# A change to a kernel

A Trainium2 kernel in raw Bass. Each change is traced through the code before it is run; then its result is given, and at the end why.

## The inputs

From the reference program:

~~~python
D_MODEL = 1024
BATCH = 1
SEQ = 1024
DEPTH = 1
DEC_BATCH = 8
DEC_SEQ = 1
PAST_LEN = 8192
PAGE_SIZE = 128
LRU_W = D_MODEL
LRU_HEADS = 16
LRU_BLOCK = LRU_W // LRU_HEADS
LRU_C = 8.0
CONV_W = 4
SSD_INNER = D_MODEL
SSD_HEADS = 16
SSD_HEAD_DIM = SSD_INNER // SSD_HEADS
SSD_GROUPS = 2
SSD_STATE = 128
SSD_CHUNK = 128
SSD_CONV_DIM = SSD_INNER + 2 * SSD_GROUPS * SSD_STATE
MIX_W = LRU_W + SSD_INNER
IN_COLS = 2 * LRU_W + SSD_INNER + SSD_CONV_DIM + SSD_HEADS
SPLITS = (LRU_W, 2 * LRU_W, 2 * LRU_W + SSD_INNER, 2 * LRU_W + SSD_INNER + SSD_CONV_DIM)
N_EXPERT_GROUPS = 4
EXPERTS_PER_GROUP = 8
N_EXPERTS = N_EXPERT_GROUPS * EXPERTS_PER_GROUP
TOP_K = 2
D_FF_EXPERT = D_MODEL // 2
MOE_BLOCK = 128
N_MOD = 6
LN_EPS = 1e-5
RMS_EPS = 1e-6
kernel_name = 'hymba_rglru_ssd_hmoe_step'
~~~

The reference program's inputs, by name, type and shape:

~~~text
x_prompt: float32 [1, 1024, 1024]
x_sample: float32 [8, 1, 1024]
c_prompt: float32 [1, 1024]
c_sample: float32 [8, 1024]
state_lru_conv: float32 [1, 8, 3, 1024]
state_lru_h: float32 [1, 8, 1024]
state_ssd_conv: float32 [1, 8, 3, 1536]
state_ssd: float32 [1, 8, 16, 64, 128]
w_ada: float32 [1, 1024, 6144]
b_ada: float32 [1, 6144]
w_in: float32 [1, 1024, 4624]
lru_conv_w: float32 [1, 4, 1024]
lru_conv_b: float32 [1, 1024]
lru_wa: float32 [1, 16, 64, 64]
lru_ba: float32 [1, 16, 64]
lru_wx: float32 [1, 16, 64, 64]
lru_bx: float32 [1, 16, 64]
lru_lambda: float32 [1, 1024]
lru_norm_g: float32 [1, 1024]
ssd_conv_w: float32 [1, 4, 1536]
ssd_conv_b: float32 [1, 1536]
ssd_dt_bias: float32 [1, 16]
ssd_a_log: float32 [1, 16]
ssd_d: float32 [1, 16]
ssd_norm_g: float32 [1, 1024]
w_out: float32 [1, 2048, 1024]
ln1_g: float32 [1, 1024]
ln1_b: float32 [1, 1024]
w_rg: float32 [1, 1024, 4]
b_rg: float32 [1, 4]
w_re: float32 [1, 1024, 32]
b_re: float32 [1, 32]
w_gate: float32 [1, 32, 1024, 512]
w_up: float32 [1, 32, 1024, 512]
w_down: float32 [1, 32, 512, 1024]
ln2_g: float32 [1, 1024]
ln2_b: float32 [1, 1024]
~~~

## The kernel

This version passes the check below. Parts that the changes do not touch are left out, as marked.

~~~python
from contextlib import ExitStack
import numpy as np
import concourse.bass as bass
from concourse import mybir
F32 = mybir.dt.float32
F32R = mybir.dt.float32r
I32 = mybir.dt.int32
U32 = mybir.dt.uint32
ALU = mybir.AluOpType
ACT = mybir.ActivationFunctionType
AX = mybir.AxisListType
P = 128
D = 1024
KT = D // P
SEQ = 1024
NT = SEQ // P
DEC = 8
CONV = 4
HEADS = 16
# ... lines 20 to 29 left out
CAP = 32
NOV = 64
# ... lines 32 to 37 stand in the diff
RMS_EPS = 1e-6
LRU_C = 8.0
class Chain:
    def __init__(self, eng, sem, base=0):
        self.eng, self.sem, self.base, self.n = eng, sem, base, 0
# ... lines 43 to 46 left out
def build_step(nc, x_prompt, x_sample, c_prompt, c_sample, state_lru_conv, state_lru_h, state_ssd_conv,
# ... lines 48 to 55 left out
    def dram(name, shape, dt=F32):
        return nc.dram_tensor(name, shape, dt, kind="Internal").ap()
    with ctx:
        NTT = NT + 1
        NBLK = NE + NOV + 8
        NO_TOKEN = 4096
        QW = P // CAP
# ... lines 63 to 69 stand in the diff
        xp1_d = dram("xp1_d", [SEQ + DEC, D])
        v_d = dram("v_d", [SEQ + DEC, D])
        f_d = dram("f_d", [2 * (SEQ + DEC), D])
# ... lines 73 to 76 left out
        yS = sb("yS", [P, 2 * KT, DEC])
# ... lines 78 to 87 left out
        PS = ctx.enter_context(nc.psum_tensor("PS", [P, 8, 512], F32))
        WORDS, SPLIT = 47640, 23936
        BIG = 2 * KT * TE + 4 * D
        upper_scope = ExitStack()
        upper = sb("upper", [P, WORDS - SPLIT], scope=upper_scope)
# ... lines 93 to 96 left out
        wo_scope.close()
        ring_scope = ExitStack()
# ... lines 99 to 105 stand in the diff
        wdts = sb("wdts", [P, 2, KT, HEADS], F32R, scope=first)
        sb("upper_end", [P, WORDS - SPLIT - BIG - 2 * KT * HEADS], scope=first)
        arena = sb("arena", [P, SPLIT], scope=first)
        exd = sb("exd", [P, KT, 2 * DEC], scope=first)
        Dch = sb("Dch", [P, KT], scope=first)
        def at(off, *dims, parts=P, base=None):
            n = int(np.prod(dims))
            a = base
            if base is None:
                a, off = (arena, off) if off < SPLIT else (upper, off - SPLIT)
            assert off + n <= a.shape[1], (off, dims)
            v = a[0:parts, off:off + n]
            if len(dims) == 2:
                v = v.rearrange("p (a b) -> p a b", a=dims[0])
            if len(dims) == 3:
                v = v.rearrange("p (a b c) -> p a b c", a=dims[0], b=dims[1])
            assert len(dims) < 4
            return v
# ... lines 124 to 129 left out
        dtr = sb("dtr", [P, 8, NT + 1, HEADS], scope=first)
        DT, DTA, ACS, TOT, CD, DXW = [dtr[:, i, :, :] for i in range(6)]
        wdt = sb("wdt", [P, KT, HEADS], scope=first)
        dtb = sb("dtb", [P, 2, HEADS], scope=first)
        Dh = sb("Dh", [HEADS, 1], scope=first)
# ... lines 135 to 145 stand in the diff
        cin, cs = [at(1024 * i, D, parts=9) for i in range(2)]
        prow = at(8448, D, parts=42)
# ... lines 148 to 151 left out
        xb2 = [at(A0 + 1060 * b, 1060) for b in range(2)]
        cacc = [at(16840 + TE * b, TE) for b in range(2)]
        cth = [at(18952 + TE * b, TE) for b in range(2)]
        xo = [at(21064 + TE * b, TE) for b in range(2)]
        xlc, gl, thr, thi, la, lt, yl = [at(TE * i, TE) for i in range(7)]
        la2 = yl
        xst = at(7 * TE, KT, P)
        SEG, ER = [at(A0 + 2048 * i, HEADS, P) for i in range(2)]
        zst, ysC, xw, xdt = [at(18816 + 1024 * i, KT, P) for i in range(4)]
        S = [at(12672 + 1024 * i, KT, P) for i in range(2)]
# ... lines 162 to 164 left out
        xbl = bada4[:, :, :].rearrange("p a n -> p (a n)")[:, 0:1060]
        wraw = [at(40832 + 2048 * b + 1024, KT, P) for b in range(2)]
        dcT = at(A0 + 520, 2 * DEC, parts=HEADS)
# ... lines 168 to 171 left out
        bcsb = at(0, 4, DEC * P)
        NS = 6
# ... lines 174 to 180 stand in the diff
        itmp = at(47400, NBLK).bitcast(I32)
        dtT = [at(o, 512, parts=HEADS) for o in (23176, 47128)]
        tokid = at(46208, NTT).bitcast(I32)
        in_first = []
        def sem(name):
            s = nc.alloc_semaphore(name)
            in_first.append(s)
            return s
# ... lines 189 to 224 left out
        uh_ready = sem("uh_ready")
        ul_ready = sem("ul_ready")
# ... lines 227 to 229 left out
        px_copied = [sem(f"px_copied{b}") for b in range(2)]
# ... lines 231 to 234 left out
        xo_stored = [sem(f"xo_stored{b}") for b in range(2)]
        cur_ready = [sem(f"cur_ready{b}") for b in range(2)]
        s0_loaded = [sem(f"s0_loaded{i}") for i in range(NS)]
        sn_stored = [sem(f"sn_stored{i}") for i in range(NS)]
        bcs_loaded = sem("bcs_loaded")
        xS_loaded = sem("xS_loaded")
        zS_loaded = sem("zS_loaded")
# ... lines 242 to 244 left out
        yr_ready = sem("yr_ready")
        ys_copied = sem("ys_copied")
        bcr_stored = sem("bcr_stored")
        acs_stored = sem("acs_stored")
# ... lines 249 to 254 left out
        xst_loaded = sem("xst_loaded")
        ysc_ready = sem("ysc_ready")
# ... lines 257 to 265 left out
        state_ready = sem("state_ready")
# ... lines 267 to 272 stand in the diff
        r_mm = sem("r_mm")
# ... lines 274 to 279 left out
        yl_ready = sem("yl_ready")
# ... lines 281 to 285 left out
        vector_once = sem("vector_once")
        (CS_READY, CT_READY, PT_READY, LAM_READY, DTE_IN, DTA_READY,
         DC_READY, BCR_READY, DCH_READY, EX_READY, ACS_COPIED, DXE_IN, ACST_READY) = \
            (1, 2, 4, 5, 6, 7, 8, 9, 10, 11, 13, 14, 15)
        scalar_once = sem("scalar_once")
# ... lines 291 to 298 stand in the diff
            @block.sync
            def _(sp):
# ... lines 301 to 310 left out
                def load_pair(c):
                    for s in range(2):
                        sp.dma_start(pair[c][s], wada_t[:, :, s * D + 256 * c:s * D + 256 * (c + 1)])\
# ... lines 314 to 325 left out
                sp.dma_start(dtb[:, 0, :], ssd_dt_bias[0:1, :].to_broadcast([P, HEADS])).then_inc(small_loaded, 16)
                sp.dma_start(dtb[:, 1, :], ssd_a_log[0:1, :].to_broadcast([P, HEADS])).then_inc(small_loaded, 16)
                sp.dma_start(wdt[:, :, :], win_t[:, :, COL_DT:COL_DT + HEADS]).then_inc(small_loaded, 16)
# ... lines 329 to 348 left out
                for j in range(NT):
# ... lines 350 to 353 left out
                    sp.wait_ge(acs_stored, 16)
# ... lines 355 to 370 stand in the diff
                        sp.wait_ge(i_mm, j)
# ... lines 372 to 394 left out
            def _(gp):
                step = Chain(gp, gc)
                step(gp.memset(ident[:, :], 0.0))
                gp.affine_select(out=ident[:, :], in_=ident[:, :], compare_op=ALU.not_equal, fill=1.0, base=0,
                                 pattern=[[-1, P]], channel_multiplier=1).then_inc(gpsimd_once, 1)
# ... lines 400 to 422 left out
                gp.affine_select(out=tri[:, :], in_=ones[:, :], compare_op=ALU.is_ge, fill=0.0, base=0,
                                 pattern=[[1, P]], channel_multiplier=-1).then_inc(gpsimd_once, 1)
# ... lines 425 to 427 left out
                gp.affine_select(out=EX, in_=EX, compare_op=ALU.is_ge, fill=0.0, base=HD - 1,
                                 pattern=[[-P, KT], [-1, P]], channel_multiplier=HD).then_inc(gpsimd_once, 1)
# ... lines 430 to 434 left out
                step(gp.affine_select(out=tokv[:, :], in_=tokv[:, :], compare_op=ALU.is_ge, fill=0.0,
                                      base=SEQ + DEC - 1, pattern=[[-P, NTT]], channel_multiplier=-1))
                step(gp.tensor_copy(tokS[:, 0, :], tokv[:, :]))
                step(gp.tensor_scalar(tokS[:, 1, :], tokv[:, :], float(QW * (SEQ + DEC)), None, ALU.add))
                step(gp.affine_select(out=tokS[:, 1, :], in_=tokS[:, 1, :], compare_op=ALU.is_ge, fill=0.0,
                                      base=SEQ + DEC - 1, pattern=[[-P, NTT]], channel_multiplier=-1))
# ... lines 441 to 448 stand in the diff
                with gp.Fori(0, 4) as i:
                    for b in range(2):
                        gp.wait_ge(xo_ready[b], i + 1)
                        gp.dma_start(x_d[bass.ds(i * 2 + b, 1), :, :].rearrange("a p t -> (a p) t"),
                                     xo[b]).then_inc(xo_stored[b], 16)
                        gp.wait_ge(xo_stored[b], i * 16 + 16)
                        gp.sem_inc(pool_gate, 1)
                s_in = state_ssd[0].rearrange("b (k h) p n -> k (h p) b n", h=2)
                s_out = sample_ssd[0].rearrange("b (k h) p n -> k (h p) b n", h=2)
# ... lines 458 to 464 stand in the diff
                    gp.dma_start(s0[k % NS], s_in[k]).then_inc(s0_loaded[k % NS], 16)
                def sn_out(k):
                    gp.wait_ge(yr_ready, k + 1)
                    gp.dma_start(s_out[k], s0[k % NS]).then_inc(sn_stored[k % NS], 16)
# ... lines 469 to 472 left out
                gp.dma_start(xS, x_d[:, :, SEQ:TE].rearrange("k p t -> p k t")).then_inc(xS_loaded, 16)
# ... lines 474 to 485 left out
                gp.tensor_tensor(xdS, xS[:, :, CONV - 1:4 * DEC:CONV], exd[:, :, 0:DEC], ALU.mult).then_inc(xdS_ready, 1)
                for k in range(3, NS):
# ... lines 488 to 495 left out
                z_out(4)
# ... lines 497 to 512 stand in the diff
                gp.memset(S[0], 0.0).then_inc(gpsimd_once, 1)
                gp.memset(BDa, 0.0).then_inc(gpsimd_once, 1)
                gp.memset(BDx, 0.0).then_inc(gpsimd_once, 1)
                step(gp.tensor_tensor(xdS, xS[:, :, CONV - 1:4 * DEC:CONV],
                                      Dch[:, :].unsqueeze(2).to_broadcast([P, KT, DEC]), ALU.mult))
# ... lines 518 to 524 stand in the diff
                        .then_inc(ysc_stored, 16)
                    gp.wait_ge(yl_ready, j + 1)
                    gp.dma_start(y_d[j], yl[:, 0:SEQ]).then_inc(yl_stored, 16)
                gp.wait_ge(ysc_stored, NT * 16)
# ... lines 529 to 534 stand in the diff
                for t in range(1, NT, 2):
                    act.dma_start(xt[t], x_prompt[0, t * P:(t + 1) * P, :]).then_inc(xt_loaded[t], 16)
                act.wait_ge(c_loaded, 32)
                act.activation(cs, cin, ACT.Tanh, scale=0.5).then_inc(scalar_once, 1)
                def xnT_out(t):
                    act.wait_ge(xnT_mm, t + 1)
                    act.activation(uT[:, :, t * P:(t + 1) * P],
                                   PS[:, 2 * (t % 2):2 * (t % 2) + 2, :].rearrange("p a (k t) -> p (a k) t", t=P),
                                   ACT.Copy).then_inc(xnT_ready, 1)
                act.wait_ge(c_zeroed, 2)
                for t in range(NT + 1):
                    rows = P if t < NT else DEC
                    act.wait_ge(var_ready, t + 1)
                    act.activation(lnst[0:rows, t % 2, 14:15], lnst[0:rows, t % 2, 13:14], ACT.Sqrt,
                                   bias=eps[0:rows, :]).then_inc(std_ready, 1)
# ... lines 550 to 553 left out
                act.activation(sm[:, 1, 0:8], sm[:, 0, 0:8], ACT.Exp, scale=-1.0).then_inc(scalar_once, 1)
                def conv_tile(b, r, t):
# ... lines 556 to 568 stand in the diff
                    act.activation(cso[:, bass.ds(t + KT, 1), 3:27].rearrange("p a (r k) -> p (a r) k", k=3),
                                   rows[:, :, 1:4], ACT.Copy).then_inc(al, 1)
# ... lines 571 to 573 left out
                    act.activation(cth[b], cacc[b], ACT.Tanh).then_inc(cth_ready[b], 1)
                def w_high(b, r, raw=None):
                    act.wait_ge(w_loaded[b], r * 16 + 16)
                    act.wait_ge(proj_mm[b], r)
                    act.activation(wss[b][:, 0, :, :], wsl[b] if raw is None else raw, ACT.Copy).then_inc(wh_ready[b], 1)
                w_high(0, 0)
                for k in range(KT):
# ... lines 581 to 584 left out
                    act.activation(us[:, 0, k, :], uT[:, k, :], ACT.Copy).then_inc(uh_ready, 1)
                act.wait_ge(small_loaded, 64)
                act.activation(wdts[:, 0, :, :], wdt[:, :, :], ACT.Copy).then_inc(uh_ready, 1)
# ... lines 588 to 594 stand in the diff
                        w_high(b, i + 1)
                        conv_tile(b, i, i * 2 + b)
                act.wait_ge(tensor_once, DTP_MM)
                act.wait_ge(mod_stored, 128)
                for a in range(2):
                    act.activation(dtT[a], PS[0:HEADS, 6 + a, :], ACT.Copy).then_inc(scalar_once, 1)
# ... lines 601 to 609 left out
                def s_decay(k):
                    act.wait_ge(vector_once, EX_READY)
                    act.wait_ge(s0_loaded[k % NS], 16 * (k // NS) + 16)
                    for n in range(DEC):
                        ins = act.activation(s0[k % NS][:, n, :], s0[k % NS][:, n, :], ACT.Copy,
# ... lines 615 to 639 left out
                for j in range(NT):
# ... lines 641 to 647 left out
                    act.activation(Btok, PS[:, 7, 0:2 * P].rearrange("p (g n) -> p g n", g=2), ACT.Copy)\
                        .then_inc(btok_ready, 1)
                    act.wait_ge(proj_mm[0], j + 11)
# ... lines 651 to 662 stand in the diff
                        .then_inc(al, 1)
                    act.wait_ge(seg_ready, j + 1)
                    act.activation(SEG, SEG, ACT.Exp).then_inc(segx_ready, 1)
                    if j + 1 < NT:
                        w_high(0, 11 + j, wraw[0])
# ... lines 668 to 678 stand in the diff
                                   bias=PT1[:, j, 5:6]).then_inc(thr_ready, 1)
                    act.wait_ge(thr_ready, j + 1)
                    act.activation(lt, thr, ACT.Tanh, scale=spl[:, j, 0:1], bias=spl[:, j, 0:1]).then_inc(lt_ready, 1)
                    act.activation(la, thr, ACT.Exp, scale=spl[:, j, 1:2], bias=spl[:, j, 1:2]).then_inc(la_ready, 1)
                    act.wait_ge(la_ready, j + 1)
                    if j > 0:
                        act.wait_ge(yl_stored, j * 16)
                        act.wait_ge(ys_copied, j)
                    act.activation(la2, la, ACT.Square).then_inc(la2_ready, 1)
                    act.wait_ge(i_mm, j + 1)
                    act.activation(thi.rearrange("p (a t) -> p a t", a=3), copy3(3), ACT.Tanh, scale=0.5,
# ... lines 690 to 695 left out
                act.activation(co.rearrange("p (a n) -> p a n", a=5), PS[0:27, 0:5, :], ACT.Copy).then_inc(scalar_once, 1)
                act.wait_ge(tensor_once, SO_MM)
                act.activation(So, PS[:, 6:8, :].rearrange("p a (k n) -> p (a k) n", n=P), ACT.Copy).then_inc(scalar_once, 1)
                act.wait_ge(tensor_once, HO_MM)
                act.activation(ho.rearrange("p (a n) -> p a n", a=2), PS[0:9, 0:2, :], ACT.Copy).then_inc(scalar_once, 1)
            @block.tensor
            def _(pe):
                pe.wait_ge(gpsimd_once, IDENT_MADE)
# ... lines 704 to 707 left out
                pe.wait_ge(vector_once, CT_READY)
# ... lines 709 to 720 left out
                def ada_pair(c):
# ... lines 722 to 724 left out
                    for k in range(KT):
                        for g in range(4):
                            mm = pe.matmul(PS[32 * g:32 * g + 32, 6 + c % 2, 0:P], cT[:, k, :],
                                           pair[c][g // 2][:, k, P * (g % 2):P * (g % 2) + P],
# ... lines 729 to 754 left out
                def project_split(b, w_round, by_slice=False, half_way=None):
                    pe.wait_ge(wh_ready[b], w_round + 1)
                    pe.wait_ge(wl_ready[b], w_round + 1)
                    for k in range(KT):
# ... lines 759 to 762 left out
                        if by_slice:
                            pe.wait_ge(uh_ready, k + 1)
# ... lines 765 to 771 stand in the diff
                for t in range(KT):
                    if t > 1:
                        pe.wait_ge(px_copied[t % 2], t // 2)
# ... lines 775 to 780 left out
                with pe.Fori(4, 6) as i:
                    for b in range(2):
                        pe.wait_ge(px_copied[b], i)
# ... lines 784 to 787 left out
                for s in range(2):
                    for k in range(KT):
                        for i, j in PARTS:
                            mm = pe.matmul(PS[0:HEADS, 6 + s, :], wdts[:, i, k, :], us[:, j, k, 512 * s:512 * s + 512],
# ... lines 792 to 796 left out
                pe.wait_ge(gpsimd_once, EX_MADE)
# ... lines 798 to 801 left out
                for t in range(NT):
# ... lines 803 to 809 stand in the diff
                project_split(1, 6)
                pe.wait_ge(scalar_once, CDS_READY)
                pe.transpose(PS[0:HEADS, 7, 392:392 + DEC], DT[0:DEC, NT, :], ident[0:DEC, 0:DEC])
                pe.transpose(PS[0:HEADS, 7, 392 + DEC:392 + 2 * DEC], CD[0:DEC, NT, :], ident[0:DEC, 0:DEC])\
                    .then_inc(tensor_once, 1)
                for i in range(4):
                    mm = pe.transpose(PS[0:DEC, 6, P * i:P * (i + 1)], BC[:, i, S0:TE:CONV], ident[:, :])
# ... lines 817 to 830 left out
                pe.wait_ge(gpsimd_once, TRI_MADE)
# ... lines 832 to 839 left out
                def chunk_products(j):
                    part = slice(j * P, (j + 1) * P)
                    if j > 0:
                        pe.wait_ge(ysc_ready, j)
# ... lines 844 to 850 left out
                for j in range(NT):
# ... lines 852 to 854 left out
                    pe.wait_ge(xst_loaded, j * 16 + 16)
                    pe.wait_ge(cbm_ready, j + 1)
                    pe.wait_ge(btok_ready, j + 1)
                    for k in range(KT):
                        mm = pe.transpose(PS[:, 6 + k // 4, P * (k % 4):P * (k % 4) + P], xst[:, k, :], ident[:, :])
# ... lines 860 to 872 left out
                    pe.wait_ge(xl_copied, j + 1)
                    for a in range(3):
                        mm = pe.matmul(PS[:, a, 0:CH], BDa, xlc[:, a * CH:(a + 1) * CH], start=True, stop=True)
# ... lines 876 to 878 left out
                    for h in range(HEADS):
# ... lines 880 to 889 left out
                    for a in range(3):
                        mm = pe.matmul(PS[:, 3 + a, 0:CH], BDx, xlc[:, a * CH:(a + 1) * CH], start=True, stop=True)
                    mm.then_inc(i_mm, 1)
                pe.wait_ge(ysc_ready, NT)
# ... lines 894 to 902 left out
                pe.wait_ge(yl_ready, NT)
# ... lines 904 to 907 left out
            def _(ve):
# ... lines 909 to 932 left out
                def x_stats(t, rows):
                    q, d = slice(0, rows), t % 2
# ... lines 935 to 939 left out
                def x_norm(t, rows):
                    q, d = slice(0, rows), t % 2
# ... lines 942 to 953 left out
                def w_low(b, r, raw=None):
                    ve.wait_ge(wh_ready[b], r + 1)
                    ve.tensor_tensor(wss[b][:, 1, :, :], wsl[b] if raw is None else raw, wss[b][:, 0, :, :],
# ... lines 957 to 967 left out
                step(ve.tensor_scalar(badaP[64:128, :, :], badaP[64:128, :, :], 1.0, None, ALU.add))
# ... lines 969 to 976 stand in the diff
                    ve.wait_ge(ss_mm, c + 1)
                    ve.tensor_copy(ssT[:, :, 2 * c:2 * c + 2, :],
# ... lines 979 to 985 stand in the diff
                        if k == 2 * c:
                            step(ve.tensor_tensor(rows, rows, ssT[:, 1, 2 * c:2 * c + 2, 1:9], ALU.mult))
                            ve.tensor_tensor(rows, rows, ssT[:, 0, 2 * c:2 * c + 2, 1:9], ALU.add).then_inc(sample_ready, 1)
                def u_low(k):
                    ve.wait_ge(uh_ready, k + 1)
                    ve.tensor_tensor(us[:, 1, k, :], uT[:, k, :], us[:, 0, k, :], ALU.subtract).then_inc(ul_ready, 1)
# ... lines 992 to 1006 left out
                def conv(out, row, cur, st, done):
                    st(ve.tensor_scalar(out, row[:, 0:TE], cur[:, 0:1], cur[:, 4:5], ALU.mult, ALU.add))
                    for k in (1, 2):
                        st(ve.scalar_tensor_tensor(out=out, in0=row[:, k:k + TE], scalar=cur[:, k:k + 1], in1=out,
                                                   op0=ALU.mult, op1=ALU.add))
                    ve.scalar_tensor_tensor(out=out, in0=row[:, 3:3 + TE], scalar=cur[:, 3:4], in1=out,
                                            op0=ALU.mult, op1=ALU.add).then_inc(done, 1)
                def conv_tile(b, r, t, out):
# ... lines 1015 to 1019 left out
                    conv(cacc[b], xb2[b], cur2[b], Chain(ve, vl, t * 3), conv_done[b])
                    ve.wait_ge(conv_done[b], r + 1)
                    ve.wait_ge(cth_ready[b], r + 1)
                    ve.scalar_tensor_tensor(out=out, in0=cth[b], scalar=1.0, in1=cacc[b], op0=ALU.add, op1=ALU.mult)\
                        .then_inc(xo_ready[b], 1)
                ve.wait_ge(uh_ready, KT + 1)
                ve.tensor_tensor(wdts[:, 1, :, :], wdt[:, :, :], wdts[:, 0, :, :], ALU.subtract).then_inc(ul_ready, 1)
# ... lines 1027 to 1034 stand in the diff
                    ve.tensor_tensor(modS[r], PS[:, 5 + r, :], bada4[:, r, :], ALU.add).then_inc(mod_ready, 1)
                for r in (1, 2):
                    with ve.Fori(2 * r - 2, 2 * r) as i:
                        for b in range(2):
                            w_low(b, i + 1)
                            ve.wait_ge(xo_stored[b], i * 16)
                            conv_tile(b, i, i * 2 + b, xo[b])
# ... lines 1042 to 1052 left out
                step(ve.tensor_tensor(raw[:, 0:NT, :], PS[:, 6, 128:256].rearrange("p (t h) -> p t h", h=HEADS),
                                      dtb[:, 0:1, :].to_broadcast([P, NT, HEADS]), ALU.add))
# ... lines 1055 to 1059 left out
                ve.scalar_tensor_tensor(out=DTA, in0=DT, scalar=-1.0, in1=dtb[:, 1:2, :].to_broadcast([P, NT + 1, HEADS]),
# ... lines 1061 to 1063 left out
                def s_step(k):
                    g, s = k // 4, s0[k % NS]
# ... lines 1066 to 1074 left out
                    ve.tensor_reduce(yr[:, k, :], t2t, AX.X, ALU.add).then_inc(yr_ready, 1)
                    ve.wait_ge(yr_ready, k + 1)
                ve.wait_ge(tensor_once, DC_MM)
                ve.tensor_copy(dcT, PS[0:HEADS, 7, 392:392 + 2 * DEC]).then_inc(vector_once, 1)
# ... lines 1079 to 1097 left out
                ve.tensor_copy(ACS[:, 0:NT, :], PS[:, 7, 0:P].rearrange("p (c h) -> p c h", h=HEADS))\
                    .then_inc(vector_once, 1)
                ve.tensor_copy(TOT[:, 0:NT, :], PS[:, 7, P:2 * P].rearrange("p (c h) -> p c h", h=HEADS))\
# ... lines 1101 to 1104 left out
                ve.tensor_copy(acsT, PS[:, 7, 2 * P:3 * P]).then_inc(vector_once, 1)
# ... lines 1106 to 1114 left out
                ve.wait_ge(gpsimd_once, XB_ZEROED)
# ... lines 1116 to 1124 left out
                for j in range(NT):
                    ve.wait_ge(er_ready, j + 1)
                    for h in range(HEADS):
                        ins = ve.tensor_scalar(SEG[:, h, :], SEG[:, h, :], ACS[:, j, h:h + 1], 0.0, ALU.subtract, ALU.min)
# ... lines 1129 to 1134 stand in the diff
                    ve.wait_ge(xt_mm, j + 1)
                    if j == 0:
                        ve.wait_ge(xo_stored[0], 16 * 8)
                        ve.wait_ge(xo_stored[1], 16 * 8)
                    xps = PS[:, 6:8, :].rearrange("p a (h q) -> p (a h) q", q=HD)
                    st(ve.tensor_tensor(heads(xdt), xps, per_head(DT, j).to_broadcast([P, HEADS, HD]), ALU.mult))
                    ve.tensor_tensor(heads(xw), xps, per_head(DXW, j).to_broadcast([P, HEADS, HD]), ALU.mult)\
# ... lines 1142 to 1157 left out
                    for h in range(HEADS):
# ... lines 1159 to 1169 left out
                    for k in range(KT):
                        if k == KT // 2:
                            ve.wait_ge(y_mm, j + 1)
                        ins = ve.scalar_tensor_tensor(out=ysC[:, k, :], in0=xst[:, k, :], scalar=Dch[:, k:k + 1],
# ... lines 1174 to 1176 left out
                    ve.scalar_tensor_tensor(out=ysC, in0=ysC, scalar=0.5, in1=zst, op0=ALU.mult, op1=ALU.mult)\
                        .then_inc(ysc_ready, 1)
# ... lines 1179 to 1185 left out
                    st(ve.memset(la[:, S0 - 1:TE:CONV], 0.0))
                    st(ve.tensor_copy(lt[:, S0 - 1:TE:CONV], PT1[:, j, 10:18]))
                    st(ve.tensor_tensor_scan(thr, la, lt, 0.0, ALU.mult, ALU.add))
                    if j + 1 < NT:
                        mask_products(j + 1)
# ... lines 1191 to 1199 stand in the diff
        nc.clear_and_free_semaphores(in_first)
        nc.all_engine_barrier()
# ... lines 1202 to 1229 left out
        WL = [split(big, D * i, D) for i in range(2 * KT)]
        wraw_o = [at(D * i, D, base=wo_raw) for i in range(2 * KT)]
        yraw = [at4(D * i, KT, P) for i in range(3)]
        yl3 = [split(big, 16384 + D * i, KT, P) for i in range(3)]
# ... lines 1234 to 1270 left out
        def sem(name):
            return ctx.enter_context(nc.semaphore("late_" + name))
# ... lines 1273 to 1314 left out
        yl_ready = sem("yl_ready")
# ... lines 1316 to 1350 left out
        vector_once = sem("vector_once")
# ... lines 1352 to 1356 left out
        gpsimd_once = sem("gpsimd_once")
# ... lines 1358 to 1371 left out
        with nc.Block() as block:
            @block.sync
            def _(sp):
# ... lines 1375 to 1432 left out
                for x in range(NE):
# ... lines 1434 to 1453 left out
                    if x == NE - 3:
# ... lines 1455 to 1460 left out
                        sp.dma_start(xf[NT][0:DEC, :], xp1_d[SEQ:SEQ + DEC, :]).then_inc(xf_loaded[NT], 16)
# ... lines 1462 to 1466 left out
                def load_f(t, rows):
                    for a in range(2):
                        row = a * (SEQ + DEC) + t * P
# ... lines 1470 to 1487 left out
            def _(gp):
# ... lines 1489 to 1499 left out
                gp.tensor_copy(lane[:, 0:1], lane_int[:, 0:1]).then_inc(gpsimd_once, 1)
# ... lines 1501 to 1521 left out
                gp.memset(xg[1], 0.0).then_inc(gpsimd_once, 1)
                gp.wait_ge(vector_once, A_READY)
                for a in range(2):
                    gp.affine_select(out=gtmp[a], in_=gtmp[a], compare_op=ALU.is_ge, fill=0.0, base=SEQ + DEC - 1,
                                     pattern=[[-P, NTT], [0, NE]], channel_multiplier=-1).then_inc(gpsimd_once, 1)
                gp.wait_ge(vector_once, APART_READY)
                gp.tensor_tensor(inblk, inblk, tokS[:, :, :].rearrange("p a t -> p (a t)").unsqueeze(2)
                                 .to_broadcast([P, 2 * NTT, NBLK]), ALU.mult).then_inc(gpsimd_once, 1)
                gp.wait_ge(gpsimd_once, XG_ZEROED)
# ... lines 1531 to 1561 left out
            def _(act):
                def wo_high(i):
                    act.wait_ge(wo_loaded[i // 4], 16)
                    col = 9 if i < KT else 8
                    act.activation(WH[i], wraw_o[i], ACT.Copy, scale=PT1[:, i % KT, col:col + 1]).then_inc(wh_ready, 1)
                def y_high(h):
# ... lines 1568 to 1570 left out
                    act.activation(yh[h % 2], yraw[h % 3], ACT.Copy).then_inc(yh_ready, 1)
# ... lines 1572 to 1582 left out
                def pa_out(q):
                    act.wait_ge(pa_mm, q + 1)
                    act.wait_ge(rs_ready, q + 1)
                    if q == QD:
                        act.activation(dpart, PS[:, 0, :], ACT.Copy, scale=rs[q % 2][:, 0:1]).then_inc(pa_read, 1)
# ... lines 1588 to 1597 left out
                def v_out(q):
# ... lines 1599 to 1601 left out
                    act.activation(vT[:, :, 0:r], PS[:, 6:8, :].rearrange("p a (k t) -> p (a k) t", t=P)[:, :, 0:r],
                                   ACT.Copy).then_inc(vT_ready, 1)
# ... lines 1604 to 1623 left out
                for q in range(1, NTT):
# ... lines 1625 to 1650 left out
                    if q == 1:
                        act.wait_ge(ysd_zeroed, 2)
                        act.activation(ySs[:, :, 0:DEC], yS[:, :, :], ACT.Copy).then_inc(ysdh_ready, 1)
                        act.activation(ysDq, yS[:, :, :], ACT.Square).then_inc(ysdq_ready, 1)
# ... lines 1655 to 1661 left out
                def hb_out(u):
                    act.wait_ge(gu_mm, u * QW + QW)
                    act.wait_ge(hT_mm, u)
                    act.activation(hb, PS[:, 3, 0:FH], ACT.Copy).then_inc(hb_ready, 1)
                def half_tanh(u):
                    act.wait_ge(hT_mm, u + 1)
                    act.wait_ge(h1_ready, u)
                    act.activation(hth, half[:, :, 0, :], ACT.Tanh, scale=0.5).then_inc(hth_ready, 1)
                def y_out(u, j, b):
                    act.wait_ge(down_mm, u + 1)
                    act.wait_ge(yo_stored[b], j * 16)
                    act.activation(yo[b], PS[:, 6, 0:DQ], ACT.Copy).then_inc(yo_ready, 1)
                def gate_copy(u, before):
                    new = act.value_load(ctl[0:1, bass.ds(u, 1)], min_val=0, max_val=1)
                    with act.If(new > 0):
# ... lines 1677 to 1679 left out
                        for q in range(QW):
                            act.wait_ge(gu_mm, before * QW + (q + 1))
                            act.activation(wcur[:, 1024 * q:1024 * q + 1024], ring[:, bass.ds(w + 1024 * q, 1024)],
                                           ACT.Copy).then_inc(gate_copied, 1)
# ... lines 1684 to 1713 left out
                for t in range(NTT):
                    rows = P if t < NT else DEC
# ... lines 1716 to 1722 left out
            def _(pe):
# ... lines 1724 to 1766 left out
                def out_tile(q):
                    t = ORDER[q]
                    for half in range(2):
                        h = 2 * t + half
                        pe.wait_ge(yh_ready, h + 1)
                        pe.wait_ge(yl_ready, h + 1)
# ... lines 1773 to 1812 left out
                pe.wait_ge(gpsimd_once, AM_READY)
# ... lines 1814 to 1825 left out
                pe.wait_ge(gpsimd_once, PLACES_READY)
# ... lines 1827 to 1901 left out
            def _(ve):
# ... lines 1903 to 1908 left out
                def y_low(h):
                    ve.wait_ge(yh_ready, h + 1)
                    ve.wait_ge(ysq_ready, h + 1)
                    ve.tensor_tensor(yl3[h % 3], yraw[h % 3], yh[h % 2], ALU.subtract).then_inc(yl_ready, 1)
# ... lines 1913 to 2054 left out
                ve.wait_ge(gpsimd_once, AM_READY)
# ... lines 2056 to 2095 left out
                ve.wait_ge(gpsimd_once, ROWIDX_MADE)
# ... lines 2097 to 2265 left out
~~~

## The check

Each version is built for the chip and then run in the instruction-level simulator with its race detector on. The run must end, and the outputs must be finite and agree with the reference within bounds. A version can fail by a data race, a semaphore race, a deadlock, NaN or inf, wrong values, a read of memory that it has not written, or a refusal by the build. The simulator fills memory that was never written with NaN and refuses most reads of bytes that still belong to an earlier tile. The race detector takes semaphore waits and drains, with what follows from them, as order. Queue order serves between TensorE's matmuls and transposes, except in the row-tile case below; on another engine it does not order a compute instruction's write after an earlier compute instruction's read, whatever the distance. It also counts as data races, when nothing orders them, two engines on one PSUM bank and 32-partition quadrant, reads included; two matmuls from different row tiles of one tiling mode into one bank and quadrant; and two Pool instructions in which different Q7 cores both read or both write the same 16 partitions, the cores being counted from each operand's start partition. A wait on an engine's compute instruction covers its earlier compute instructions. Most reads of SBUF or PSUM bytes last written under another tensor's name are refused, padding included.

## Change 1, to the kernel above

~~~diff
--- before.py
+++ after.py
@@ -32,6 +32,8 @@
 NMOD = 6
 TE = SEQ + DEC * CONV
 CH = TE // 3
+TU = SEQ + DEC
+CU = TU // 3
 S0 = SEQ + CONV - 1
 ALPHA = 2.0 ** 0.25
 LN_EPS = 1e-5
@@ -63,7 +65,7 @@
         DQ = D // QW
         mod_d = dram("mod_d", [1 + DEC, NMOD * D])
         x_d = dram("x_d", [KT, P, TE])
-        z_d = dram("z_d", [KT, P, TE])
+        z_d = dram("z_d", [KT, P, TU])
         y_d = dram("y_d", [2 * KT, P, SEQ])
         acs_d = dram("acs_d", [NT, HEADS * P])
         bcs_d = dram("bcs_d", [4, DEC * P])
@@ -99,7 +101,7 @@
         ring = sb("ring", [P, 11 * KT * FF], scope=ring_scope)
         ring_scope.close()
         big = sb("big", [P, BIG], F32R)
-        us = big[:, 0:2 * KT * TE].rearrange("p (s k t) -> p s k t", s=2, k=KT)
+        us = big[:, 0:2 * KT * TU].rearrange("p (s k t) -> p s k t", s=2, k=KT)
         wss = [big[:, 2 * KT * TE + 2048 * b:2 * KT * TE + 2048 * b + 2048].rearrange("p (s k c) -> p s k c", s=2, k=KT)
                for b in range(2)]
         first = ExitStack()
@@ -135,11 +137,11 @@
         bada4 = sb("bada4", [P, 3, 512], scope=first)
         lnst = sb("lnst", [P, 2, 16], scope=first)
         sm = sb("sm", [P, 8, 24], scope=first)
-        uT = at(0, KT, TE)
+        uT = at(0, KT, TU)
         BC = at(8448, 4, TE)
         wsl = [at(12672 + 1024 * b, KT, P) for b in range(2)]
         A0 = 14720
-        pair = [[at(23936 + 8448 * s + 2112 * c, KT, 256) for s in range(2)] for c in range(4)]
+        pair = [[at(SPLIT + (KT * s + 2 * c) * TU, KT, 256) for s in range(2)] for c in range(4)]
         late = [at(8448 + 2048 * b, 2048) for b in range(2)]
         xt = [at(A0 + 1024 * t, D) for t in range(NT)]
         xt.append(at(22912, D, parts=DEC))
@@ -174,7 +176,7 @@
         s0 = [at(o, DEC, P) for o in (4096, 5120, 6144, A0 + 1024, A0 + 2048, A0 + 3072)]
         t2t = at(7168, DEC, P)
         xS = at(23176, KT, 4 * DEC)
-        zS = at(23432, KT, 4 * DEC)
+        zS = at(23432, KT, DEC)
         xdS, yr = at(23688, KT, DEC), at(23752, KT, DEC)
         acsT = at(47000, P)
         EX = at(45184, KT, P, parts=HEADS)
@@ -267,6 +269,8 @@
         y_mm = sem("y_mm")
         yhalf_mm = sem("yhalf_mm")
         xl_copied = sem("xl_copied")
+        xl_spread = sem("xl_spread")
+        px_spread = [sem(f"px_spread{b}") for b in range(2)]
         lhist_set = sem("lhist_set")
         xlc_ready = sem("xlc_ready")
         gl_ready = sem("gl_ready")
@@ -291,8 +295,8 @@
         (CSIG_READY, LAMEXP, DTT_READY, DT_EXP, CDS_READY, DXE_READY, CO_READY, SO_READY, HO_READY) = \
             (1, 2, 4, 6, 7, 9, 10, 11, 12)
         gpsimd_once = sem("gpsimd_once")
-        (IDENT_MADE, TRI_MADE, EX_MADE, _, UZ, XB2_ZEROED, XB_ZEROED, BD_ZEROED) = \
-            (1, 2, 3, 6, 7, 9, 11, 13)
+        (IDENT_MADE, TRI_MADE, EX_MADE, XB2_ZEROED, XB_ZEROED, BD_ZEROED) = \
+            (1, 2, 3, 8, 10, 12)
         win_t = w_in[0].rearrange("(k p) n -> p k n", p=P)
         wada_t = w_ada[0].rearrange("(k p) n -> p k n", p=P)
         with nc.Block() as block:
@@ -355,16 +359,19 @@
                     if j > 0:
                         sp.wait_ge(y_mm, j)
                     else:
-                        sp.wait_ge(yr_ready, KT)
-                        for i in range(NS):
-                            sp.wait_ge(sn_stored[i], 16 * ((KT + NS - 1 - i) // NS))
+                        for i in (3, 4, 5):
+                            sp.wait_ge(sn_stored[i], 16)
                     sp.dma_start(SEG, acs_d[j:j + 1, :].to_broadcast([P, HEADS * P])
                                  .rearrange("p (h l) -> p h l", h=HEADS)).then_inc(r_loaded, 16)
+                    if j > 0:
+                        sp.wait_ge(ysc_ready, j)
+                    else:
+                        sp.wait_ge(yr_ready, KT)
+                        for b in range(2):
+                            sp.wait_ge(xo_stored[b], 16 * 4)
+                    sp.dma_start(xst, x_d[:, :, j * P:(j + 1) * P].rearrange("k p t -> p k t")).then_inc(xst_loaded, 16)
                     for b in range(2):
                         sp.wait_ge(xo_stored[b], 16 * 8)
-                    if j > 0:
-                        sp.wait_ge(ysc_ready, j)
-                    sp.dma_start(xst, x_d[:, :, j * P:(j + 1) * P].rearrange("k p t -> p k t")).then_inc(xst_loaded, 16)
                     sp.dma_start(zst, z_d[:, :, j * P:(j + 1) * P].rearrange("k p t -> p k t")).then_inc(zst_loaded, 16)
                     sp.wait_ge(gpsimd_once, BD_ZEROED)
                     if j > 0:
@@ -441,8 +448,6 @@
                 gp.tensor_scalar(desc[:, :], itmp[:, 0:EG], -1.0, float(EG), ALU.mult, ALU.add).then_inc(gpsimd_once, 1)
                 gp.tensor_copy(eidx[:, :], itmp[:, 0:NE]).then_inc(gpsimd_once, 1)
                 gp.tensor_copy(qidx[:, :], itmp[:, :]).then_inc(gpsimd_once, 1)
-                gp.wait_ge(vector_once, CT_READY)
-                gp.memset(uT[:, :, SEQ:TE], 0.0).then_inc(gpsimd_once, 1)
                 gp.wait_ge(xnT_mm, NT)
                 for b in range(2):
                     gp.memset(xb2[b][:, 0:3], 0.0).then_inc(gpsimd_once, 1)
@@ -458,7 +463,7 @@
                 def z_out(n):
                     b, i = n % 2, n // 2
                     gp.wait_ge(xo_ready[b], i + 7)
-                    gp.dma_start(z_d[n], xo[b]).then_inc(xo_stored[b], 16)
+                    gp.dma_start(z_d[n], xo[b][:, 0:TU]).then_inc(xo_stored[b], 16)
                 def s0_in(k):
                     if k >= NS:
                         gp.wait_ge(sn_stored[k % NS], 16 * (k // NS))
@@ -497,16 +502,16 @@
                 sn_out(3)
                 sn_out(4)
                 z_out(5)
+                gp.wait_ge(vector_once, ACST_READY)
+                gp.dma_start(acs_d.rearrange("c (h l) -> (c h) l", h=HEADS), acsT).then_inc(acs_stored, 16)
                 sn_out(5)
                 sn_out(6)
                 z_out(6)
                 sn_out(7)
                 z_out(7)
-                gp.wait_ge(vector_once, ACST_READY)
-                gp.dma_start(acs_d.rearrange("c (h l) -> (c h) l", h=HEADS), acsT).then_inc(acs_stored, 16)
                 for b in range(2):
                     gp.wait_ge(xo_stored[b], 16 * 8)
-                gp.dma_start(zS, z_d[:, :, SEQ:TE].rearrange("k p t -> p k t")).then_inc(zS_loaded, 16)
+                gp.dma_start(zS, z_d[:, :, SEQ:TU].rearrange("k p t -> p k t")).then_inc(zS_loaded, 16)
                 gp.wait_ge(mod_stored, 128)
                 gp.memset(xbl[:, 0:3], 0.0).then_inc(gpsimd_once, 1)
                 gp.wait_ge(wl_ready[0], 10)
@@ -518,7 +523,7 @@
                 step(gp.tensor_tensor(yr, yr, xdS, ALU.add))
                 step(gp.tensor_scalar(yr, yr, 0.5, None, ALU.mult))
                 gp.wait_ge(zS_loaded, 16)
-                step(gp.tensor_tensor(yS[:, KT:2 * KT, :], yr, zS[:, :, CONV - 1:4 * DEC:CONV], ALU.mult))
+                step(gp.tensor_tensor(yS[:, KT:2 * KT, :], yr, zS, ALU.mult))
                 for j in range(NT):
                     gp.wait_ge(ysc_ready, j + 1)
                     gp.dma_start(y_d[KT:2 * KT, :, j * P:(j + 1) * P].rearrange("k p t -> p k t"), ysC)\
@@ -529,6 +534,10 @@
                 gp.wait_ge(yl_stored, NT * 16)
             def copy3(b):
                 return PS[:, b:b + 3, 0:CH]
+            def tokens3(b):
+                return PS[:, b:b + 3, 0:CU]
+            def sample8(b):
+                return PS[:, b + 2, CU - DEC:CU]
             @block.scalar
             def _(act):
                 step = Chain(act, ac)
@@ -556,13 +565,15 @@
                     act.wait_ge(proj_mm[b], r + 1)
                     act.wait_ge(gpsimd_once, XB2_ZEROED)
                     act.wait_ge(conv_done[b], r)
-                    act.activation(xb2[b][:, 3:3 + TE].rearrange("p (a t) -> p a t", a=3), copy3(3 * b),
-                                   ACT.Copy).then_inc(px_copied[b], 1)
-                    act.wait_ge(px_copied[b], r + 1)
+                    act.activation(xb2[b][:, 3:3 + TU].rearrange("p (a t) -> p a t", a=3), tokens3(3 * b),
+                                   ACT.Copy).then_inc(px_spread[b], 1)
+                    act.wait_ge(px_spread[b], r + 1)
                     rows = xb2[b][:, SEQ + 3:SEQ + 3 + 4 * DEC].rearrange("p (r k) -> p r k", k=4)
+                    act.activation(rows[:, :, 3], sample8(3 * b), ACT.Copy).then_inc(px_copied[b], 1)
                     act.wait_ge(cur_ready[b], r + 1)
                     act.activation(rows[:, :, 0:3], cur2[b][:, 5:29].rearrange("p (r k) -> p r k", k=3),
                                    ACT.Copy).then_inc(hist_set[b], 1)
+                    act.wait_ge(px_copied[b], r + 1)
                     act.wait_ge(hist_set[b], r + 1)
                     act.activation(cso[:, bass.ds(t + KT, 1), 0:3].rearrange("p a k -> p (a k)"),
                                    xb2[b][:, SEQ:SEQ + 3], ACT.Copy).then_inc(al, 1)
@@ -588,7 +599,7 @@
                 def z_tile(b, i):
                     act.wait_ge(proj_mm[b], i + 7)
                     act.wait_ge(xo_ready[b], i + 6)
-                    act.activation(cth[b].rearrange("p (a t) -> p a t", a=3), copy3(3 * b), ACT.Tanh,
+                    act.activation(cth[b][:, 0:TU].rearrange("p (a t) -> p a t", a=3), tokens3(3 * b), ACT.Tanh,
                                    scale=0.5).then_inc(cth_ready[b], 1)
                 with act.Fori(0, 6) as i:
                     for b in range(2):
@@ -651,12 +662,14 @@
                     if j > 0:
                         act.wait_ge(xlc_ready, j)
                     act.wait_ge(gpsimd_once, XB_ZEROED)
-                    act.activation(xbl[:, 3:3 + TE].rearrange("p (a t) -> p a t", a=3), copy3(0),
-                                   ACT.Copy).then_inc(xl_copied, 1)
-                    act.wait_ge(xl_copied, j + 1)
+                    act.activation(xbl[:, 3:3 + TU].rearrange("p (a t) -> p a t", a=3), tokens3(0),
+                                   ACT.Copy).then_inc(xl_spread, 1)
+                    act.wait_ge(xl_spread, j + 1)
                     rows = xbl[:, SEQ + 3:SEQ + 3 + 4 * DEC].rearrange("p (r k) -> p r k", k=4)
+                    act.activation(rows[:, :, 3], sample8(0), ACT.Copy).then_inc(xl_copied, 1)
                     act.activation(rows[:, :, 0:3], PT1[:, j, 18:42].rearrange("p (r k) -> p r k", k=3),
                                    ACT.Copy).then_inc(lhist_set, 1)
+                    act.wait_ge(xl_copied, j + 1)
                     act.wait_ge(lhist_set, j + 1)
                     act.activation(cso[:, j, 0:3], xbl[:, SEQ:SEQ + 3], ACT.Copy).then_inc(al, 1)
                     act.activation(cso[:, j, 3:27].rearrange("p (r k) -> p r k", k=3), rows[:, :, 1:4], ACT.Copy)\
@@ -668,11 +681,12 @@
                     act.wait_ge(proj_mm[1], j + 11)
                     if j > 0:
                         act.wait_ge(yl_ready, j)
+                        act.wait_ge(ys_copied, j)
                     if j == 0:
                         act.wait_ge(yr_ready, KT)
                         for i in range(NS):
                             act.wait_ge(sn_stored[i], 16 * ((KT + NS - 1 - i) // NS))
-                    act.activation(gl.rearrange("p (a t) -> p a t", a=3), copy3(3), ACT.Gelu_apprx_tanh)\
+                    act.activation(gl[:, 0:TU].rearrange("p (a t) -> p a t", a=3), tokens3(3), ACT.Gelu_apprx_tanh)\
                         .then_inc(gl_ready, 1)
                     act.wait_ge(r_mm, j + 1)
                     act.activation(thr.rearrange("p (a t) -> p a t", a=3), copy3(0), ACT.Tanh, scale=0.5,
@@ -765,7 +779,7 @@
                             pe.wait_ge(ul_ready, k + 1)
                         for i, j in PARTS:
                             for a in range(3):
-                                mm = pe.matmul(PS[:, 3 * b + a, 0:CH], wss[b][:, i, k, :], us[:, j, k, a * CH:(a + 1) * CH],
+                                mm = pe.matmul(PS[:, 3 * b + a, 0:CU], wss[b][:, i, k, :], us[:, j, k, a * CU:(a + 1) * CU],
                                                start=(k == 0 and (i, j) == PARTS[0]),
                                                stop=(k == KT - 1 and (i, j) == PARTS[-1]))
                     mm.then_inc(proj_mm[b], 1)
@@ -803,7 +817,7 @@
                     pe.transpose(PS[:, 6, 128 + HEADS * t:128 + HEADS * (t + 1)], dtT[t // 4][:, P * (t % 4):P * (t % 4) + P],
                                  ident[0:HEADS, 0:HEADS])
                 for k in range(KT):
-                    mm = pe.matmul(PS[0:DEC, 6, 128 + HEADS * NT:128 + HEADS * NTT], uT[:, k, S0:TE:CONV], wdt[:, k, :],
+                    mm = pe.matmul(PS[0:DEC, 6, 128 + HEADS * NT:128 + HEADS * NTT], uT[:, k, SEQ:TU], wdt[:, k, :],
                                    start=(k == 0), stop=(k == KT - 1))
                 mm.then_inc(tensor_once, 1)
                 pe.wait_ge(xo_ready[1], 6)
@@ -969,8 +983,7 @@
                 step(ve.tensor_scalar(bada4[0:64, 2, :], bada4[0:64, 2, :], 1.0, None, ALU.add))
                 ve.wait_ge(xnT_ready, NT)
                 ve.wait_ge(xnT_mm, NT + 1)
-                ve.wait_ge(gpsimd_once, UZ)
-                step(ve.tensor_copy(uT[:, :, S0:TE:CONV], PS[:, 0, 0:64].rearrange("p (k t) -> p k t", k=KT)))
+                step(ve.tensor_copy(uT[:, :, SEQ:TU], PS[:, 0, 0:64].rearrange("p (k t) -> p k t", k=KT)))
                 def u_pair(c):
                     ve.wait_ge(ada_mm, c + 1)
                     ve.tensor_tensor(modP[:, c, :], PS[:, 6 + c % 2, 0:P], badaP[:, c, :], ALU.add).then_inc(mod0_ready, 1)
@@ -979,7 +992,7 @@
                                    PS[:, 4 + c % 2, 0:P].rearrange("p (s i n) -> p s i n", s=2, i=2)[:, :, :, 0:9])\
                         .then_inc(ss_ready, 1)
                     ve.wait_ge(ss_ready, c + 1)
-                    rows = uT[:, 2 * c:2 * c + 2, S0:TE:CONV]
+                    rows = uT[:, 2 * c:2 * c + 2, SEQ:TU]
                     for k in (2 * c, 2 * c + 1):
                         ve.tensor_scalar(uT[:, k, 0:SEQ], uT[:, k, 0:SEQ], ssT[:, 1, k, 0:1], ssT[:, 0, k, 0:1],
                                          ALU.mult, ALU.add).then_inc(u_ready, 1)
@@ -1027,8 +1040,9 @@
                 def z_tile(b, i):
                     ve.wait_ge(cth_ready[b], i + 7)
                     ve.wait_ge(xo_stored[b], i * 16 + 64)
-                    ve.scalar_tensor_tensor(out=xo[b].rearrange("p (a t) -> p a t", a=3),
-                                            in0=cth[b].rearrange("p (a t) -> p a t", a=3), scalar=1.0, in1=copy3(3 * b),
+                    ve.scalar_tensor_tensor(out=xo[b][:, 0:TU].rearrange("p (a t) -> p a t", a=3),
+                                            in0=cth[b][:, 0:TU].rearrange("p (a t) -> p a t", a=3), scalar=1.0,
+                                            in1=tokens3(3 * b),
                                             op0=ALU.add, op1=ALU.mult).then_inc(xo_ready[b], 1)
                 def mod_out(r):
                     ve.wait_ge(late_mm, KT * r)
@@ -1129,6 +1143,7 @@
                     ins.then_inc(seg_ready, 1)
                     if j == 0:
                         mask_products(0)
+                    ve.wait_ge(xl_copied, j + 1)
                     ve.wait_ge(lhist_set, j + 1)
                     ve.wait_ge(al, j * 2 + 26)
                     conv(xlc, xbl, PT1[:, j, :], st, xlc_ready)
@@ -1191,9 +1206,8 @@
                     st(ve.tensor_copy(hso[:, j, 0:1], thr[:, SEQ - 1:SEQ]))
                     st(ve.tensor_copy(hso[:, j, 1:9], thr[:, S0:TE:CONV]))
                     ve.wait_ge(gl_ready, j + 1)
-                    ve.tensor_tensor(yl, thr, gl, ALU.mult).then_inc(yl_ready, 1)
-                    ve.wait_ge(yl_ready, j + 1)
-                    ve.tensor_copy(yS[:, j, :], yl[:, S0:TE:CONV]).then_inc(ys_copied, 1)
+                    ve.tensor_tensor(yl[:, 0:SEQ], thr[:, 0:SEQ], gl[:, 0:SEQ], ALU.mult).then_inc(yl_ready, 1)
+                    ve.tensor_tensor(yS[:, j, :], thr[:, S0:TE:CONV], gl[:, SEQ:TU], ALU.mult).then_inc(ys_copied, 1)
                     if j + 1 < NT:
                         w_low(1, 11 + j, wraw[1])
                 ve.wait_ge(ys_copied, NT)
~~~

### Trace

1. Hunks in order.
 - TU = 1032 and CU = 344 are added.
 - z_d shrinks to TU. us, uT and pair are re-pitched.
 - zS becomes [P, 8, 8].
 - Semaphores xl_spread and px_spread[2] are added.
 - The gpsimd_once constants drop by one.
 - sync: the j == 0 waits for SEG, xst and zst are regrouped.
 - gpsimd: the uT memset and a CT_READY wait are removed, z_out stores TU columns, the acs_d store moves up, and zS is loaded and used densely.
 - scalar: conv_tile, z_tile and the chunk body read tokens3/sample8, and gl gains a ys_copied wait.
 - tensor: projections use CU, and the sample dt uses uT[:, k, SEQ:TU].
 - vector: dense sample columns, z_tile over TU, an xl_copied wait, and yl split from yS.

2. Layout. uT takes 8*1032 = 8256 words, below BC at 8448. us takes 16512 words of big, below wss at 16896. The pair slots start at 23936 + (8s+2c)*1032: pair[0][0] = 23936..25984, pair[1][0] = 26000..28048, pair[3][1] = 38384..40432. Slot (c, s) lies exactly under us[:, s, 2c:2c+2, :], as the old 8448s + 2112c did with pitch 1056. Waits written per k therefore guard the same slices. wraw at 41856 is untouched.

3. PSUM columns. Projection writes PS[:, 3b+a, 0:344]. Sample tokens are columns 1024..1031. Bank a = 2 starts at 688, so they sit at 336..343, which is `CU - DEC:CU`. The remaining copy3 reads are thr and thi; their matmuls still write 0:CH. A matmul output of 344 fp32 fits one bank, which the Trainium skill's PSUM page caps at 512.

4. conv_tile in xb2. The first ACT write fills 3..1034, leaving samples densely at 1027..1034. Is the overwrite ordered? `act.wait_ge(px_spread[b], r + 1)` precedes both the rows[:, :, 3] write (1030, 1034, ... 1058) and the rows[:, :, 0:3] write. Together they cover 1027..1058, and conv reads up to 3+1056-1 = 1058. The old position of sample r was 3+1027+4r = 1030+4r, so values match. The cso copies wait for both px_copied and hist_set. Trip r = 0 waits for 1, and r = 5 for 6, one increment per trip.

5. Who frees the banks? PE waits on px_copied, now raised by the sample8 read. A wait on an ACT instruction covers the earlier spread read, so both reads precede the rewrite. The VectorE waits in conv_tile are left out; hist_set is raised after both other writes on ACT, so it or px_copied with it still covers them. Reusing xb2 waits for conv_done as before.

6. Chunk xbl. The same pattern holds: xl_spread at j+1, then sample8(0), then the history. PE's BDa matmul into banks 0..2 waits for xl_copied, hence for both reads. VectorE waits for xl_copied, lhist_set and al at 2j+26 before conv. The next spread waits for xlc_ready j, which follows the al wait and so the cso reads.

7. gpsimd_once. Increments are ident 1, tri 2, EX 3, desc 4, eidx 5, qidx 6. The two xb2 memsets reach 8, xbl and S[0] reach 10, and BDa and BDx reach 12. The new constants agree.

8. The removed memset and CT_READY wait. Are any uT columns now unwritten? ACT writes 0..1023 of each k and VectorE writes 1024..1031 from PS bank 0. That is the whole 1032, so us reads nothing stale. The next Pool memset, on xb2, still waits for xnT_mm NT. VectorE's sample write waits for xnT_ready NT and xnT_mm NT+1. Those PE transposes follow PE's own CT work, since PE waits for `CT_READY` before them; the uT columns over cin/cs were already written by ACT on that basis.

9. SEG at j = 0. SEG is 14720..16768 and ER is 16768..18816. s0[3], s0[4] and s0[5] start at 15744, 16768 and 17792, end at 18816, and each holds just one k. Waiting for sn_stored[3..5] >= 16 closes them, and each store waited for yr_ready k+1. dcT at 15240 lies under SEG: acs_stored implies ACST_READY 15, later than EX_READY 11, whose data came from PE reading dcT. The xb2 reads by ACT precede s_decay(3), hence sn_stored[3].

10. xst is 7392..8416 over t2t 7168..8192. `sp.wait_ge(yr_ready, KT)` closes t2t. s0[2] ends at 7168, outside. Its x_d source needs the eight x tiles: xo_stored[b] >= 64. Can a z store meet that count early? Pool waits for 16, 32, 48, 64 on each slot inside the Fori before any z_out, so no. zst at 18816 overlaps cth and cacc, and still waits for 128, after which every z tile is consumed and stored.

11. Does anything else lean on r_loaded for all stores? thi (3168..4224), la, lt and yl lie over s0[0..2]. ACT's gl at j = 0 waits for yr_ready KT and every sn_stored before writing any of them. xlc at 0..1055 lies over bcsb, read in VectorE's own steps, which it follows with yr_ready waits. Btok's address is left out.

12. Early ACST_READY wait on Pool, a possible deadlock. VectorE's z tile 6 needs xo_stored[0] >= 112, namely z0, z2, z4. Tile 7 needs z1, z3, z5. z_out(5) is issued before the new wait. s0_in(6) and s0_in(7) appear nowhere in the fully printed tail, so they precede it; they need sn_stored[0] and [1], also earlier. The XB_ZEROED wait on VectorE follows the acsT copy. No printed producer of ACST needs sn_out(5) or later. The cycle does not form from these lines, though the middle of VectorE's program is left out.

13. z path. cth and xo use 0:TU on both engines, VectorE waits for cth_ready, and the store is [P, TU] into z_d[n]. zS [P, 8, 8] matches yr in shape, and z_d's SEQ:TU columns are samples 0..7.

14. yl and yS. yS takes thr[:, 1027::4] (8 values) times gl[:, 1024:1032]. This product now reads thr and gl after yl_ready fires. Does ACT overwrite them too soon? gl waits for both yl_ready j and ys_copied j, and thr is written later on the same queue, after that wait. la2, aliasing yl, waits for yl_stored and ys_copied. At j = 7 the final ys_copied NT wait closes yS.

15. Operands. sample8 is [P, 8] into stride-4 SBUF on ACT, legal. VectorE z_tile takes one PSUM tensor input. uT[:, k, SEQ:TU] as stationary gives 8 output partitions. Three semaphores are added; the total cannot be formed.

16. Forecast. The riskiest new access is SEG's earlier load over s0[3] and dcT, closed by `sp.wait_ge(sn_stored[i], 16)` with acs_stored. Next is Pool's earlier ACST wait, closed by z_out(5) preceding it. No fault was found; the remaining doubt is in left-out lines, so a pass is expected.

Verdict before the run: it passes the check (chance of passing: 80 in 100).

### Result

The version passed the check.

## Why change 1 passed

A near version failed with a data race:

~~~text
RaceCondition: Single-core race (core 0)
WRITE(big) without proper synchronization with prior op WRITE(upper) that updates pair_loaded3 to 16, but this WRITE only waited on pair_loaded3 >= 0. The prior op is SDMA packets on HWDGE queue of SP (qSPDynamicHW) engines 0,1,2,3,4,5,6,7,8,9,10,11,12,13,14,15 (#14 on engine 0).
Prior Instruction I-66 :  SP DMACopy out=[dt.float32@upper_set+6336:[[23704, 128], [256, 8], [1, 256]]] in=[dt.float32@in_w_ada_dram_set+768:[[6144, 128], [786432, 8], [1, 256]]] queue=qSPDynamicHW mode=Copy oob_is_err=True cce_op=AluOpType.bypass single_packet=False ant_dge_precooked=True  update:S[pair_loaded3]+=16
[cut]
~~~

From that version to this one:

~~~diff
--- before.py
+++ after.py
@@ -142,5 +142,5 @@
         wsl = [at(12672 + 1024 * b, KT, P) for b in range(2)]
         A0 = 14720
-        pair = [[at(23936 + 8448 * s + 2112 * c, KT, 256) for s in range(2)] for c in range(4)]
+        pair = [[at(SPLIT + (KT * s + 2 * c) * TU, KT, 256) for s in range(2)] for c in range(4)]
         late = [at(8448 + 2048 * b, 2048) for b in range(2)]
         xt = [at(A0 + 1024 * t, D) for t in range(NT)]
~~~

The layout of `us` was the easiest thing to break. `us`, at the start of `big`, reuses the bytes of the `pair` tiles in `upper`, and its pitch shrinks from 1056 to 1032 words. With the waits as they are, it is enough that `pair[c][s]` stays inside `us[:, s, 2c:2c+2, :]`. The line `at(SPLIT + (KT * s + 2 * c) * TU, KT, 256)` does this: each tile takes 2048 of the 2064 words of its two slices, so a write of slice k meets only pair k // 2.

The near version kept `8448 * s + 2112 * c`. There `pair[3][0]` is words 6336 to 8383 of `upper`, which matches `upper_set+6336` in the message. With the new pitch `us[:, 1, 0, :]` begins at 8 * 1032 = 8256 and covers the last 128 words of that tile. The message has a WRITE(big) that waited only on `pair_loaded3 >= 0`. The writer is likely the `u_low(0)` output, which needs pair 0's work but not pair 3's load; the message does not name it. At the old pitch that slice began at 8448, past the tile's end at 8384.

The deciding rule, that a write over bytes an earlier DMA wrote must be ordered after it, comes from the message. The DMA page of the Trainium skill agrees that only the full semaphore count shows that the data landed.

The trace in hindsight. The forecast was right. Step 2 decided it: it recomputed the slots at the new pitch and matched slot (c, s) to `us[:, s, 2c:2c+2, :]`, which is what the near version lacked. Its claim about waits per k rests on left-out lines. Step 16 ranked SEG's earlier load above this, while the near run shows the pair pitch as a demonstrated hazard. Steps 5, 11 and 12 also leaned on left-out lines: VectorE's waits in `conv_tile`, the address of `Btok` and the middle of VectorE's program. The pass settles the open doubts over the earlier `ACST_READY` wait and the three added semaphores. It shows nothing about the chip, which was not run.

To carry over. When a tensor's pitch changes and it reuses bytes of earlier tiles under per-slice waits, recompute each old tile's start and end against the new slices, the boundary between the two halves included.
